# A change to a kernel

A Trainium2 kernel in Tile for eight cores. Each change is traced through the code before it is run; then its result is given, and at the end why.

## The inputs

From the reference program:

~~~python
D_MODEL = 1024
BATCH = 1
SEQ = 512
DEPTH = 2
CHUNK = 64
EPS = 1e-6
N_EVEN = (DEPTH + 1) // 2
N_ODD = DEPTH // 2
A_WIDTH = 512
A_BLOCKS = 8
A_BLOCK = A_WIDTH // A_BLOCKS
CONV_WIDTH = 4
RG_C = 8.0
B_HEADS = 8
B_HEAD_DIM = 64
B_WIDTH = B_HEADS * B_HEAD_DIM
LEFT_CHUNKS = 8
BAND = LEFT_CHUNKS + 1
REL_CLIP = 256
AB_IN = 2 * A_WIDTH + 3 * B_WIDTH
AB_MIX = A_WIDTH + B_WIDTH
C_HEADS = 8
C_DK = 128
C_DV = 128
C_WIDTH = C_HEADS * C_DK
C_IN = 2 * C_HEADS * C_DK + 2 * C_HEADS * C_DV
N_GROUPS = 4
EXPERTS_PER_GROUP = 8
N_EXPERTS = N_GROUPS * EXPERTS_PER_GROUP
TOP_K = 2
D_EXPERT = 512
MOE_BLOCK = 128
kernel_name = "hybrid_rglru_chunkattn_hgrn2_hmoe"
_drawn_inputs = setup_float32
def setup_float32(seed: int = 0) -> dict:
    key = jax.random.key(0)
    ks = jax.random.split(key, 24)
    def nrm(k, shape, scale):
        return jax.random.normal(k, shape, jnp.float32) * scale
    u = jax.random.uniform(ks[11], (N_EVEN, A_WIDTH), jnp.float32, minval=0.9, maxval=0.999)
    log_a = jnp.log(u) / RG_C
    rg_lambda = log_a - jnp.log(-jnp.expm1(log_a))
    return {
        "x": nrm(ks[0], (BATCH, SEQ, D_MODEL), 1.0),
        "norm_mix_g": 1.0 + nrm(ks[1], (DEPTH, D_MODEL), 0.02),
        "norm_ffn_g": 1.0 + nrm(ks[2], (DEPTH, D_MODEL), 0.02),
        "norm_final_g": 1.0 + nrm(ks[3], (D_MODEL,), 0.02),
        "ab_w_in": nrm(ks[4], (N_EVEN, D_MODEL, AB_IN), D_MODEL ** -0.5),
        "ab_conv_w": nrm(ks[5], (N_EVEN, CONV_WIDTH, A_WIDTH), CONV_WIDTH ** -0.5),
        "ab_conv_b": nrm(ks[6], (N_EVEN, A_WIDTH), 0.01),
        "rg_w_a": nrm(ks[7], (N_EVEN, A_BLOCKS, A_BLOCK, A_BLOCK), A_BLOCK ** -0.5),
        "rg_b_a": nrm(ks[8], (N_EVEN, A_WIDTH), 0.01),
        "rg_w_x": nrm(ks[9], (N_EVEN, A_BLOCKS, A_BLOCK, A_BLOCK), A_BLOCK ** -0.5),
        "rg_b_x": nrm(ks[10], (N_EVEN, A_WIDTH), 0.01),
        "rg_lambda": rg_lambda,
        "attn_rel_bias": nrm(ks[12], (N_EVEN, B_HEADS, 2 * REL_CLIP + 1), 0.1),
        "ab_w_out": nrm(ks[13], (N_EVEN, AB_MIX, D_MODEL), AB_MIX ** -0.5),
        "c_w_in": nrm(ks[14], (N_ODD, D_MODEL, C_IN), D_MODEL ** -0.5),
        "c_lb_logits": nrm(ks[15], (N_ODD + 1, C_WIDTH), 0.5),
        "c_norm_g": 1.0 + nrm(ks[16], (N_ODD, C_HEADS * C_DV), 0.02),
        "c_w_out": nrm(ks[17], (N_ODD, C_HEADS * C_DV, D_MODEL), (C_HEADS * C_DV) ** -0.5),
        "moe_router_group": nrm(ks[18], (DEPTH, D_MODEL, N_GROUPS), D_MODEL ** -0.5),
        "moe_router_expert": nrm(ks[19], (DEPTH, D_MODEL, N_EXPERTS), D_MODEL ** -0.5),
        "moe_w_gate": nrm(ks[20], (DEPTH, N_EXPERTS, D_MODEL, D_EXPERT), D_MODEL ** -0.5),
        "moe_w_up": nrm(ks[21], (DEPTH, N_EXPERTS, D_MODEL, D_EXPERT), D_MODEL ** -0.5),
        "moe_w_down": nrm(ks[22], (DEPTH, N_EXPERTS, D_EXPERT, D_MODEL), D_EXPERT ** -0.5),
    }
def setup_float32(seed=0):
    import zlib
    import numpy as np
    out = dict(_drawn_inputs(seed))
    spreads = {}
    factors = {'norm_final_g': 8.991, 'rg_b_a': 22.563, 'rg_b_x': 5.039, 'c_norm_g': 3.296}
    for name, (base, spread) in spreads.items():
        noise = np.random.default_rng([zlib.crc32(name.encode()), seed]).standard_normal(out[name].shape)
        drawn = base * np.exp(spread * noise) if base else spread * noise
        out[name] = __import__('jax').numpy.asarray(drawn.astype(out[name].dtype))
    for name, factor in factors.items():
        out[name] = (out[name] * factor).astype(out[name].dtype)
    return out
def setup_inputs():
    return {k: jnp.asarray(v).astype(jnp.bfloat16) for k, v in setup_float32(0).items()}
~~~

## The kernel

This version passes the check below. Parts that the changes do not touch are left out, as marked.

~~~python
import contextlib
import ml_dtypes
import numpy as np
import concourse.bass as bass
from concourse import mybir
from concourse.kernels.custom_comms import mesh
BF = mybir.dt.bfloat16
F32 = mybir.dt.float32
FR = mybir.dt.float32r
U8 = mybir.dt.uint8
I32 = mybir.dt.int32
ACT = mybir.ActivationFunctionType
OP = mybir.AluOpType
AX = mybir.AxisListType
G = [list(range(8))]
C8 = ("core_a", "core_b", "hbm")
CAP = 64
EPS = 1e-6
OVERFLOW = True
PACE = (2, 4, 0, 0)
def input_shard_spec():
    return {
        "ab_conv_w": (None, None, C8),
        "ab_conv_b": (None, C8),
        "rg_w_a": (None, C8, None, None),
        "rg_b_a": (None, C8),
        "rg_w_x": (None, C8, None, None),
        "rg_b_x": (None, C8),
        "rg_lambda": (None, C8),
        "attn_rel_bias": (None, C8, None),
        "ab_w_out": (None, None, C8),
        "c_lb_logits": (None, C8),
        "c_norm_g": (None, C8),
        "c_w_out": (None, None, C8),
        "moe_router_group": (None, C8, None),
        "moe_router_expert": (None, C8, None),
        "moe_w_gate": (None, C8, None, None),
        "moe_w_up": (None, C8, None, None),
        "moe_w_down": (None, C8, None, None),
    }
def const_table():
    p = np.arange(128)[:, None]
    f = np.arange(128)[None, :]
    ident = (p == f)
    anti = (p + f == 127)
    tri = (p < f)
    iota = np.broadcast_to(np.arange(1, CAP + 1)[None, :], (128, CAP))
    causal = (p <= f)
    tokpt = np.broadcast_to(np.stack([np.tile(p + 1, (1, 4)), np.broadcast_to(np.arange(4)[None, :], (128, 4))], axis=2).reshape(128, 8), (128, 8))
    return np.ascontiguousarray(np.concatenate([ident, anti, tri, causal, iota, tokpt], axis=1).astype(ml_dtypes.bfloat16))
def kernel(tc, ins, outs):
    with contextlib.ExitStack() as es:
        Kernel(tc, ins, outs, es).run()
class Kernel:
    def __init__(self, tc, ins, outs, es):
        self.tc, self.nc, self.ins, self.out = tc, tc.nc, ins, outs[0]
        self.cp = es.enter_context(tc.sbuf_pool(name="cp", bufs=1))
        self.wp = es.enter_context(tc.sbuf_pool(name="wp", bufs=4))
        self.ps = es.enter_context(tc.psum_pool(name="ps", bufs=8))
    fixed = None
    def bank(self, shape, dt=F32):
        if self.fixed:
            self.fixed.append(self.fixed.pop(0))
            b = self.fixed[0][:]
            n = int(np.prod(shape[1:]))
            b = (b if dt is F32 else b.bitcast(dt))[0:shape[0], 0:n]
            if len(shape) == 3:
                b = b.rearrange("p (a b) -> p a b", a=shape[1])
            if len(shape) == 4:
                b = b.rearrange("p (a b c) -> p a b c", a=shape[1], b=shape[2])
            return b
        return self.ps.tile(shape, dt, name="bank", tag="bank")
    @contextlib.contextmanager
    def exchange(self, *outs):
        with self.tc.collective(replica_groups=G, shared_outs=list(outs), sems=len(outs)) as cc:
            sems = list(cc.sems)
            def send(dst, src, **pattern):
                sem = sems.pop(0)
                inc = cc.remote_dma_broadcast_einops(dst, src, remote_sem=sem, **(pattern or {"repeat": "R p f -> S p R f"}))
                cc.wait_inc(sem, inc, acquire=[dst])
            yield send
    def table(self, name):
        return self.nc.scalar.preload_act_table_set(name)
    def after(self, inst, gate):
        info = mybir.DependencyInfo(mybir.DependencyClass.Sync, mybir.DependencyReason.DATA)
        self.tc.add_manual_dep(inst.ins, gate.ins.name, info, reason="pace")
    def run(self):
        with self.tc.manual_schedule(engines={mybir.EngineType.Activation}):
            self.body()
    def body(self):
        with self.stage("m0"):
            self.load_early()
            self.prep()
            mix = self.mixer0()
        with self.stage("e0"):
            h = self.moe(0, mix)
        with self.stage("m1"):
            mix = self.mixer1(h)
        with self.stage("e1"):
            self.moe(1, mix)
    @contextlib.contextmanager
    def stage(self, name):
        with self.tc.sbuf_pool(name=name, bufs=1, reuse_waits="tile") as self.sp:
            yield
    def load_early(self):
        nc, ins, cp, sp = self.nc, self.ins, self.cp, self.sp
        self.wif = sp.tile([128, 8, 320], FR, name="wif", tag="wif")
        self.xn = [sp.tile([128, 1024], BF, name="xn%d" % t, tag="x%d" % t) for t in range(4)]
        xv = ins["x"][0].rearrange("(t p) d -> p t d", p=128)
        tab = const_table()
        self.cb = cp.tile([128, tab.shape[1]], BF, name="cb")
        nc.scalar.dma_start(out=self.cb[:], in_=nc.inline_tensor(tab, name="cst_tab")[:, :])
        for t in range(4):
            nc.sync.dma_start(out=self.xn[t][:], in_=xv[:, t, :])
        self.rowsA = sp.tile([32, 128], BF, name="rowsA")
        nc.vector.memset(self.rowsA[:], 0.0)
        q = nc.scalar
        q.dma_start(out=self.rowsA[0:8, :], in_=ins["norm_mix_g"][0].rearrange("(k p) -> k p", p=128))
        ext = sp.tile([1, 640], BF, name="ext")
        q.dma_start(out=ext[0:1, 0:384], in_=ins["attn_rel_bias"][0, :, 129:513])
        g = nc.gpsimd
        self.spid = nc.sync.partition_id()
        self.vpid = nc.vector.partition_id()
        self.wi = sp.tile([128, 8, 320], BF, name="wi", tag="wi")
        wv = ins["ab_w_in"][0].rearrange("(k p) c -> p k c", p=128)
        for j in range(5):
            nc.sync.dma_start(out=self.wi[:, :, j * 64:(j + 1) * 64], in_=wv[:, :, bass.ds(self.spid * 64 + j * 512, 64)])
        q.dma_start(out=self.rowsA[8:12, 0:64], in_=ins["ab_conv_w"][0])
        q.dma_start(out=self.rowsA[12:13, 0:64], in_=ins["ab_conv_b"][:, :])
        q.dma_start(out=self.rowsA[13:14, 0:64], in_=ins["rg_lambda"][:, :])
        q.dma_start(out=self.rowsA[14:15, 0:64], in_=ins["rg_b_a"][:, :])
        g.dma_start(out=self.rowsA[14:15, 64:128], in_=ins["rg_b_x"][:, :])
        g.dma_start(out=self.rowsA[12:13, 64:128], in_=ins["ab_conv_b"][:, :])
        self.wgb = sp.tile([64, 2, 64], BF, name="wgb")
        g.dma_start(out=self.wgb[:, 0, :], in_=ins["rg_w_a"][0, 0])
        g.dma_start(out=self.wgb[:, 1, :], in_=ins["rg_w_x"][0, 0])
        g.tensor_copy(ext[0:1, 384:640], ext[0:1, 383:384].to_broadcast([1, 256]))
        extd = nc.dram_tensor("extd", [1, 640], BF)
        g.dma_start(out=extd[:, :], in_=ext[:])
        self.toep = sp.tile([128, 512], BF, name="toep")
        src = extd[0:1, 0:512]
        g.dma_start(out=self.toep[:], in_=bass.AP(src.tensor, src.offset, [[1, 128], [1, 512]]))
        self.rowsB = cp.tile([64, 128], BF, name="rowsB")
        nc.gpsimd.memset(self.rowsB[:], 0.0)
        g.dma_start(out=self.rowsB[0:16, :], in_=ins["norm_ffn_g"].rearrange("l (k p) -> (l k) p", p=128))
        g.dma_start(out=self.rowsB[16:24, :], in_=ins["norm_mix_g"][1].rearrange("(k p) -> k p", p=128))
        g.dma_start(out=self.rowsB[24:25, :], in_=ins["c_norm_g"][:, :])
        g.dma_start(out=self.rowsB[25:27, :], in_=ins["c_lb_logits"][:, :])
        self.wr = cp.tile([128, 2, 36], BF, name="wr")
        for l in range(2):
            g.dma_start(out=self.wr[:, l, 0:4], in_=ins["moe_router_group"][l])
            g.dma_start(out=self.wr[:, l, 4:36], in_=ins["moe_router_expert"][l])
        self.pieces = []
        self.wexp = []
        self.wo = [cp.tile([128, 8, 128], BF, name="wo%d" % l) for l in range(2)]
        self.wc = cp.tile([128, 8, 512], BF, name="wc")
        self.gfin = cp.tile([128, 128], BF, name="gfin")
        wv = ins["ab_w_out"][0]
        for h in range(2):
            self.piece(self.wo[0][64 * h:64 * h + 64], wv[512 * h:512 * h + 512, :].rearrange("(r p) m -> p r m", p=64))
        self.expert_pieces(0)
        wv = ins["c_w_in"][0].rearrange("(k p) c -> p k c", p=128)
        for j in (1, 0, 2, 3):
            self.piece(self.wc[:, :, j * 128:(j + 1) * 128], wv[:, :, bass.ds(self.spid * 128 + j * 1024, 128)])
        self.piece(self.wo[1][:], ins["c_w_out"][0].rearrange("(r p) m -> p r m", p=128))
        self.piece(self.gfin[:], ins["norm_final_g"][bass.ds(self.spid * 128, 128)].partition_broadcast(128))
    def piece(self, dst, src):
        self.pieces.append((dst, src))
    def expert_pieces(self, l, es=(0, 1, 2, 3)):
        ins, wp = self.ins, self.wp
        for e in es:
            wg = wp.tile([128, 8, 512], BF, name="wg")
            wu = wp.tile([128, 8, 512], BF, name="wu")
            wd = wp.tile([128, 4, 1024], BF, name="wd")
            for w, name in ((wg, "moe_w_gate"), (wu, "moe_w_up"), (wd, "moe_w_down")):
                v = ins[name][l, e].rearrange("(k p) f -> p k f", p=128)
                n = v.shape[1] // 2
                for h in range(2):
                    self.piece(w[:, h * n:(h + 1) * n, :], v[:, h * n:(h + 1) * n, :])
            self.wexp.append((wg, wu, wd))
    def fetch(self, n, gate=None):
        for _ in range(min(n, len(self.pieces))):
            dst, src = self.pieces.pop(0)
            d = self.nc.sync.dma_start(out=dst, in_=src)
            if gate is not None:
                self.after(d, gate)
    def prep(self):
        nc, cp, sp = self.nc, self.cp, self.sp
        cb = self.cb
        self.table("natural_log_exp_and_others")
        self.idb, self.anti, self.tri, self.iota = cb[:, 0:128], cb[:, 128:256], cb[:, 256:384], cb[:, 512:512 + CAP]
        self.hGh = [cp.tile([128, 8, 256], BF, name="hGh%d" % h) for h in range(2)]
        self.mixG = cp.tile([128, 2, 8, 256], BF, name="mixG")
        self.lgG = [cp.tile([128, 8, 74], F32, name="lgG%d" % h) for h in range(2)]
        self.onesb = cp.tile([128, 128], BF, name="onesb")
        nc.vector.memset(self.onesb[:], 1.0)
        self.tokpt = cb[:, 512 + CAP:520 + CAP].rearrange("p (t a) -> p t a", a=2)
        self.iotok = cp.tile([128, 512], mybir.dt.float16, name="iotok")
        one = sp.tile([128, 512], F32, name="one", tag="junk")
        nc.gpsimd.memset(one[:], 1.0)
        nc.vector.tensor_tensor_scan(self.iotok[:], one[:], one[:], 0.0, OP.mult, OP.add)
        self.eps = cp.tile([128, 1], F32, name="eps")
        nc.vector.memset(self.eps[:], EPS)
        self.idf = cp.tile([128, 128], F32, name="idf")
        nc.gpsimd.tensor_copy(self.idf[:], self.idb)
        self.causal_i = cp.tile([128, 128], I32, name="ci")
        nc.gpsimd.tensor_copy(self.causal_i[:], cb[:, 384:512])
        self.va = sp.tile([128, 32], F32, name="va")
    def prep_gates(self):
        nc, sp, va = self.nc, self.sp, self.va
        t = sp.tile([64, 8], F32, name="lamt")
        v = nc.vector
        lam = va[0:64, 13:14]
        v.tensor_scalar(t[:, 0:1], lam, -1.0, None, OP.mult)
        v.tensor_tensor(t[:, 0:1], t[:, 0:1], lam, OP.min)
        nc.scalar.activation(t[:, 1:2], t[:, 0:1], ACT.Exp)
        v = nc.vector
        v.tensor_scalar(t[:, 2:3], t[:, 1:2], 1.0, None, OP.add)
        nc.scalar.activation(t[:, 3:4], t[:, 2:3], ACT.Ln)
        v.tensor_scalar(t[:, 4:5], t[:, 2:3], -1.0, None, OP.add)
        v.tensor_scalar(t[:, 5:6], t[:, 4:5], 0.0, None, OP.is_equal)
        v.tensor_tensor(t[:, 3:4], t[:, 3:4], t[:, 5:6], OP.add)
        v.tensor_tensor(t[:, 4:5], t[:, 4:5], t[:, 5:6], OP.add)
        v.reciprocal(t[:, 4:5], t[:, 4:5])
        v.tensor_tensor(t[:, 3:4], t[:, 3:4], t[:, 4:5], OP.mult)
        v.tensor_tensor(t[:, 3:4], t[:, 3:4], t[:, 1:2], OP.mult)
        v.tensor_scalar(t[:, 6:7], lam, 0.0, None, OP.min)
        v.tensor_tensor(t[:, 6:7], t[:, 6:7], t[:, 3:4], OP.subtract)
        self.c8 = sp.tile([64, 2], F32, name="c8")
        v.tensor_scalar(self.c8[:, 0:1], t[:, 6:7], 4.0, None, OP.mult)
        v.tensor_scalar(self.c8[:, 1:2], t[:, 6:7], -4.0, None, OP.mult)
        self.hb = sp.tile([128, 1], F32, name="hb")
        v.tensor_scalar(self.hb[:], va[:, 14:15], 0.5, None, OP.mult)
        self.dconv = sp.tile([64, 4, 2, 64], FR, name="dconv")
        for j in range(4):
            v.tensor_scalar(self.dconv[:, j], self.idf[0:64, 0:64].unsqueeze(1).to_broadcast([64, 2, 64]), va[0:64, 8 + j:9 + j], None, OP.mult)
        self.wgr = sp.tile([64, 128], FR, name="wgr")
        v.tensor_copy(self.wgr[:], self.wgb[:].rearrange("p a b -> p (a b)"))
    def prep_late(self):
        nc, cp = self.nc, self.cp
        pv = self.bank([128, 64], BF)
        nc.tensor.transpose(pv[:], self.rowsB[:], self.idb[0:64, 0:64])
        vec = cp.tile([128, 64], F32, name="vec")
        self.vec = vec
        nc.vector.tensor_copy(vec[:], pv[:])
        self.wrf = cp.tile([128, 2, 36], F32, name="wrf")
        for l in range(2):
            nc.vector.tensor_scalar(self.wrf[:, l, :], self.wr[:, l, :], vec[:, bass.ds(self.vpid + 8 * l, 1)], None, OP.mult)
        lt = cp.tile([128, 8], F32, name="lbt")
        nc.vector.tensor_tensor(lt[:, 0:1], vec[:, 25:26], vec[:, 26:27], OP.subtract)
        nc.vector.tensor_scalar(lt[:, 0:1], lt[:, 0:1], 80.0, -80.0, OP.min, OP.max)
        nc.scalar.activation(lt[:, 1:2], lt[:, 0:1], ACT.Exp, scale=-1.0)
        nc.scalar.activation(lt[:, 4:5], lt[:, 1:2], ACT.Ln, bias=1.0)
        nc.vector.tensor_scalar(lt[:, 2:3], lt[:, 1:2], 1.0, None, OP.add)
        nc.vector.reciprocal(lt[:, 2:3], lt[:, 2:3])
        nc.vector.tensor_tensor(lt[:, 3:4], lt[:, 4:5], lt[:, 0:1], OP.add)
        nc.vector.tensor_scalar(lt[:, 3:4], lt[:, 3:4], -1.0, None, OP.mult)
        self.lb, self.lnk = lt[:, 2:3], lt[:, 3:4]
        self.gmix = cp.tile([128, 1], F32, name="gmix")
        nc.vector.tensor_copy(self.gmix[:], vec[:, bass.ds(self.vpid + 16, 1)])
    def rstd_of(self, ss, n, name):
        nc = self.nc
        o = self.cp.tile([128, n], F32, name="rstd_" + name)
        nc.scalar.activation(o[:], ss, ACT.Ln, scale=1.0 / 1024, bias=self.eps[:])
        nc.scalar.activation(o[:], o[:], ACT.Exp, scale=-0.5)
        return o
    def warm(self, n, gate=None):
        pw = self.bank([128, 480])
        for _ in range(n):
            i = self.nc.tensor.matmul(pw[:], lhsT=self.idb, rhs=self.cb[:, 0:480], start=True, stop=True)
            if gate is not None:
                info = mybir.DependencyInfo(mybir.DependencyClass.NoSync, mybir.DependencyReason.DATA)
                self.tc.add_manual_dep(i.ins, gate.ins.name, info, reason="order")
    def bcast_rows(self, rstd):
        nc, sp = self.nc, self.sp
        hl = sp.tile([128, 2, 4], BF, name="rhl")
        nc.vector.tensor_copy(hl[:, 0], rstd[:])
        nc.vector.tensor_tensor(hl[:, 1], rstd[:], hl[:, 0], OP.subtract)
        pb = self.bank([128, 512])
        for t in range(4):
            for j in range(2):
                nc.tensor.matmul(pb[:, t * 128:(t + 1) * 128], lhsT=hl[:, j, t:t + 1].to_broadcast([128, 128]), rhs=self.idb,
                                 start=j == 0, stop=j == 1)
        rb = sp.tile([128, 512], F32, name="rb")
        nc.scalar.copy(rb[:], pb[:])
        return rb
    def mixer0(self):
        nc, sp, va = self.nc, self.sp, self.va
        ss = sp.tile([128, 4], F32, name="ss0")
        junk = sp.tile([128, 1024], BF, name="junk", tag="junk")
        xT = sp.tile([128, 8, 512], FR, name="xT")
        for t in range(4):
            nc.scalar.activation(junk[:], self.xn[t][:], ACT.Square, accum_out=ss[:, t:t + 1])
            for h in range(2):
                pt = self.bank([128, 4, 128], BF)
                for k in range(4):
                    kk = h * 4 + k
                    nc.tensor.transpose(pt[:, k, :], self.xn[t][:, kk * 128:(kk + 1) * 128], self.idb)
                o = xT[:, h * 4:h * 4 + 4, t * 128:(t + 1) * 128]
                if h and t:
                    nc.scalar.copy(o, pt[:])
                else:
                    nc.vector.tensor_copy(o, pt[:])
        self.warm(15)
        pv = self.bank([128, 32], BF)
        nc.tensor.transpose(pv[:], self.rowsA[:], self.idb[0:32, 0:32])
        nc.vector.tensor_copy(va[:], pv[:])
        rstd = self.rstd_of(ss[:], 4, "a")
        for k in range(8):
            g = va[:, k:k + 1]
            nc.vector.tensor_scalar(self.wif[:, k, :], self.wi[:, k, :], g, None, OP.mult)
        wi = self.wif
        zA = self.bank([128, 512])
        zB = self.bank([128, 512])
        zV = self.bank([64, 512])
        for k in range(8):
            nc.tensor.matmul(zA[:], lhsT=wi[:, k, 0:128], rhs=xT[:, k, :], start=k == 0, stop=k == 7)
        rb = self.bcast_rows(rstd)
        for k in range(8):
            nc.tensor.matmul(zB[:], lhsT=wi[:, k, 128:256], rhs=xT[:, k, :], start=k == 0, stop=k == 7)
        self.prep_gates()
        self.fetch(16)
        xa = sp.tile([64, 515], FR, name="xa", tag="xa")
        nc.gpsimd.memset(xa[:, 0:3].bitcast(F32), 0.0)
        nc.vector.tensor_tensor(xa[:, 3:515], zA[0:64, :], rb[0:64, :], OP.mult)
        self.table("gelu_apprx_tanh_and_others")
        ga = sp.tile([64, 512], F32, name="ga", tag="ga")
        nc.vector.tensor_tensor(ga[:], zA[64:128, :], rb[64:128, :], OP.mult)
        gel = sp.tile([64, 512], F32, name="gel")
        nc.scalar.activation(gel[:], ga[:], ACT.Gelu_apprx_tanh)
        pc = self.bank([128, 512])
        for j in range(4):
            nc.tensor.matmul(pc[:], lhsT=self.dconv[:, j].rearrange("p a b -> p (a b)"), rhs=xa[:, j:j + 512], start=j == 0, stop=j == 3)
        for k in range(8):
            nc.tensor.matmul(zV[:], lhsT=wi[:, k, 256:320], rhs=xT[:, k, :], start=k == 0, stop=k == 7)
        qT = sp.tile([64, 512], FR, name="qT", tag="x0")
        kT = sp.tile([64, 512], FR, name="kT", tag="x1")
        nc.vector.scalar_tensor_tensor(qT[:], zB[0:64, :], 0.125, rb[0:64, :], OP.mult, OP.mult)
        nc.vector.tensor_tensor(kT[:], zB[64:128, :], rb[64:128, :], OP.mult)
        xc = sp.tile([128, 512], FR, name="xc", tag="x2")
        nc.scalar.activation(xc[:], pc[:], ACT.Identity, bias=va[:, 12:13])
        xcf = xc[:].bitcast(F32)
        pr = self.bank([128, 512])
        nc.tensor.matmul(pr[:], lhsT=self.wgr[:], rhs=xc[0:64, :], start=True, stop=True)
        th = sp.tile([128, 512], F32, name="th", tag="x3")
        nc.scalar.activation(th[:], pr[:], ACT.Tanh, scale=0.5, bias=self.hb[:])
        tt = sp.tile([64, 512], F32, name="ttanh", tag="ttanh")
        nc.scalar.activation(tt[:], th[0:64, :], ACT.Tanh, scale=self.c8[:, 1:2], bias=self.c8[:, 1:2])
        self.table("natural_log_exp_and_others")
        td = sp.tile([128, 128], BF, name="td")
        nc.gpsimd.memset(td[0:64, 0:64], -1e30)
        nc.scalar.copy(td[0:64, 64:128], self.toep[0:64, 64:128])
        nc.scalar.copy(td[64:128, :], self.toep[64:128, 0:128])
        vT = sp.tile([64, 512], BF, name="vT", tag="junk")
        nc.vector.tensor_tensor(vT[:], zV[:], rb[0:64, :], OP.mult)
        pvt = self.bank([128, 4, 64], BF)
        for t in range(4):
            nc.tensor.transpose(pvt[:, t, :], vT[:, t * 128:(t + 1) * 128], self.idb[0:64, 0:64])
        v = sp.tile([128, 4, 64], BF, name="v")
        nc.vector.tensor_copy(v[:], pvt[:])
        pSs = []
        for t in range(4):
            L = (t + 1) * 128
            pS = self.bank([128, 512])
            nc.tensor.matmul(pS[:, 0:L], lhsT=qT[:, t * 128:L], rhs=kT[:, 0:L], start=True, stop=False, skip_group_check=True)
            for k in range(t + 1):
                tp = td[:] if k == t else self.toep[:, (t - k) * 128:(t - k + 1) * 128]
                nc.tensor.matmul(pS[:, k * 128:(k + 1) * 128], lhsT=tp, rhs=self.anti, start=False, stop=k == t, skip_group_check=True)
            pSs.append(pS)
        a = sp.tile([64, 512], F32, name="a")
        l1 = sp.tile([64, 512], F32, name="l1", tag="wif")
        l2 = sp.tile([64, 512], F32, name="l2", tag="junk")
        ix = sp.tile([64, 512], F32, name="ix", tag="xa")
        hs = sp.tile([64, 512], F32, name="hs", tag="ga")
        mix = [self.cp.tile([128, 256], BF, name="mix%d" % h) for h in range(2)]
        P = sp.tile([128, 4, 512], BF, name="P", tag="wi")
        mx = sp.tile([128, 4, 4], F32, name="mx")
        py = self.bank([128, 512])
        for t in range(4):
            nc.vector.tensor_reduce(mx[:, t, 0:1], pSs[t][:, 0:(t + 1) * 128], AX.X, OP.max, negate=True)
        def exp_of(t):
            L = (t + 1) * 128
            nc.scalar.activation(P[:, t, 0:L], pSs[t][:, 0:L], ACT.Exp, bias=mx[:, t, 0:1], accum_out=mx[:, t, 1:2])
        def attend(t):
            L = (t + 1) * 128
            nc.vector.reciprocal(mx[:, t, 2:3], mx[:, t, 1:2])
            nc.vector.tensor_scalar(P[:, t, 0:L], P[:, t, 0:L], mx[:, t, 2:3], None, OP.mult)
            pT = self.bank([128, 4, 128], BF)
            for k in range(t + 1):
                nc.tensor.transpose(pT[:, k, :], P[:, t, k * 128:(k + 1) * 128], self.idb)
            PT = sp.tile([128, 4, 128], BF, name="PT", bufs=2)
            nc.vector.tensor_copy(PT[:, 0:t + 1, :], pT[:, 0:t + 1, :])
            for k in range(t + 1):
                self.last_mm = nc.tensor.matmul(py[64:128, t * 128:L], lhsT=v[:, k, :], rhs=PT[:, k, :], start=k == 0, stop=k == t)
        nc.vector.scalar_tensor_tensor(ix[:], th[64:128, :], 1.0, xcf[64:128, :], OP.add, OP.mult)
        nc.scalar.activation(l1[:], tt[:], ACT.Ln, scale=2.0)
        nc.scalar.activation(l2[:], tt[:], ACT.Ln, bias=1.0)
        nc.vector.tensor_tensor(l1[:], l1[:], l2[:], OP.subtract)
        nc.scalar.activation(a[:], th[0:64, :], ACT.Exp, scale=self.c8[:, 0:1], bias=self.c8[:, 0:1])
        exp_of(0)
        nc.scalar.activation(l1[:], l1[:], ACT.Exp, scale=0.5)
# ... lines 402 to 418 left out
        xres = self.cp.tile([128, 512], F32, name="xres", tag="xres")
        nc.gpsimd.tensor_copy(xres[:].unsqueeze(1), xT[:].bitcast(F32)[:, bass.ds(nc.gpsimd.partition_id(), 1), :])
        return mix, xres
    def moe(self, l, arg):
        nc, tc, cp, sp = self.nc, self.tc, self.cp, self.sp
# ... lines 424 to 427 left out
        hT = cp.tile([128, 512], F32, name="hT", tag="hT")
        mixG = [self.mixG[:, h] for h in range(2)]
        sq = cp.tile([128, 512], BF, name="sq")
        lgG, hGh, rstd = self.lgG, self.hGh, []
        lt = cp.tile([128, 4, 37], F32, name="lt")
        lgs = [cp.tile([128, 74], F32, name="lgs%d" % h) for h in range(2)]
        hb = [cp.tile([128, 2, 128], BF, name="hb%d" % h) for h in range(2)]
        hn = cp.tile([128, 512], F32, name="hn32", tag="xres") if last else None
        PEV = {mybir.EngineType.PE, mybir.EngineType.DVE}
# ... lines 437 to 472 left out
        s4 = sp.tile([128, 4, 8], F32, name="s4")
# ... lines 474 to 476 left out
        g4 = sp.tile([128, 4, 4], F32, name="g4")
        nc.vector.tensor_tensor(g4[:], gl, col(0).to_broadcast([128, 4, 4]), OP.subtract)
        oh = sp.tile([128, 4, 4], F32, name="oh")
        nc.vector.tensor_scalar(oh[:], g4[:], 0.0, -1e30, OP.is_lt, OP.mult)
        el = sp.tile([128, 4, 32], F32, name="el")
        nc.vector.tensor_tensor(el[:].rearrange("p t (g e) -> p t g e", g=4),
                                lt[:, :, 4:36].rearrange("p t (g e) -> p t g e", g=4),
                                oh[:].unsqueeze(3).to_broadcast([128, 4, 4, 8]), OP.add)
        nc.vector.tensor_reduce(col(2), el[:], AX.X, OP.max)
        o1 = sp.tile([128, 4, 32], F32, name="o1")
        nc.vector.tensor_tensor(o1[:], el[:], col(2).to_broadcast([128, 4, 32]), OP.is_equal)
        nc.vector.scalar_tensor_tensor(el[:].rearrange("p t e -> p (t e)"), o1[:].rearrange("p t e -> p (t e)"), -2e30,
                                       el[:].rearrange("p t e -> p (t e)"), OP.mult, OP.add)
        nc.vector.tensor_reduce(col(3), el[:], AX.X, OP.max)
        o2 = sp.tile([128, 4, 32], F32, name="o2")
        nc.vector.tensor_tensor(o2[:], el[:], col(3).to_broadcast([128, 4, 32]), OP.is_equal)
        mine = bass.ds(self.vpid * 4, 4)
        A = sp.tile([128, 4, 4], BF, name="A")
# ... lines 495 to 501 left out
        pos = sp.tile([128, 4, 4], F32, name="pos")
        i = nc.vector.scalar_tensor_tensor(pos[:], pp[:], 1.0, A[:], OP.add, OP.mult)
        self.fetch(3, i)
        S = self.slots(pos, hGh)
        tiG = cp.tile([128, 8, 2], F32, name="tiG")
        tail = {}
        def tokens():
            tail["ti"], i = self.slot_tokens(S)
            self.fetch(30 if last else 6, i)
            with self.exchange(tiG[:]) as send:
                send(tiG[:], tail["ti"][:])
        xg = self.dispatch(l, S, hGh, tokens)
        for h in range(2):
            nc.vector.tensor_tensor(g4[:, 2 * h:2 * h + 2, :], g4[:, 2 * h:2 * h + 2, :], rstd[h][:].unsqueeze(2).to_broadcast([128, 2, 4]), OP.mult)
        nc.scalar.activation(g4[:], g4[:], ACT.Exp)
        nc.vector.tensor_reduce(col(1), g4[:], AX.X, OP.add)
# ... lines 518 to 524 left out
        gt = sp.tile([128, 2, 4, 4], F32, name="gt")
        nc.vector.tensor_tensor(gt[:, 0], o1[:, :, mine], col(5).to_broadcast([128, 4, 4]), OP.mult)
        nc.vector.tensor_tensor(gt[:, 1], o2[:, :, mine], col(6).to_broadcast([128, 4, 4]), OP.mult)
        nc.vector.tensor_tensor(gt[:, 0], gt[:, 0], gt[:, 1], OP.add)
        ghl = sp.tile([128, 4, 8], BF, name="ghl")
        nc.vector.tensor_copy(ghl[:, :, 0:4], gt[:, 0])
        nc.vector.tensor_tensor(ghl[:, :, 4:8], gt[:, 0], ghl[:, :, 0:4], OP.subtract)
        Aall = sp.tile([128, 4, 32], BF, name="Aall")
        nc.vector.tensor_tensor(Aall[:], o1[:], o2[:], OP.add)
        PTG = sp.tile([128, 8, 1024], BF, name="PTG")
        YG = [sp.tile([128, 8, 128], BF, name="YG%d" % pr) for pr in range(2)]
        V = nc.vector
# ... lines 537 to 541 left out
        cnt = sp.tile([128, 1], I32, name="cnt")
# ... lines 543 to 546 left out
        def combine(s):
            for t in range(4 if last else 2):
                n = 128 if last else 256
                for r in range(8):
                    y, p = YG[s][:, r, :], PTG[:, r, s * 512 + t * n:s * 512 + (t + 1) * n]
                    nc.tensor.matmul(po[t][:], lhsT=p if last else y, rhs=y if last else p, start=s == 0 and r == 0, stop=s == 1 and r == 7)
        with tc.manual_schedule(engines=PEV):
            with self.exchange(YG[0][:]) as send:
                def spread(pr, r0, r1):
                    for r in range(r0, r1):
                        V.tensor_scalar(PTG[:, r, pr * 512:(pr + 1) * 512], self.iotok[:], tiG[:, r, pr:pr + 1], None, OP.is_equal)
                e.append(self.gate_up(l, 1, xg, not last))
                spread(0, 0, 8)
                if not last:
                    hTg = self.hTg = sp.tile([128, 512], F32, name="hTg")
                    V.tensor_scalar(hTg[:], hT[:], self.gmix[:], None, OP.mult)
                e.append(self.gate_up(l, 2, xg, not last))
                Y = self.down(e[:2], 0, gs)
# ... lines 565 to 570 left out
                Y = self.down(e[2:], 1, gs)
# ... lines 572 to 581 left out
        if not last:
            h2 = cp.tile([128, 512], F32, name="h2")
            h16 = cp.tile([128, 512], BF, name="h16")
# ... lines 585 to 589 left out
        h3 = sp.tile([128, 4, 128], F32, name="h3")
        pay = [sp.tile([128, 130], F32, name="pay%d" % h) for h in range(2)]
# ... lines 592 to 594 left out
        ob = sp.tile([128, 4, 1024], BF, name="ob")
        ov = self.out[0].rearrange("(t p) d -> p t d", p=128)
        payG = [sp.tile([128, 8, 130], F32, name="payG%d" % h) for h in range(2)]
        with self.exchange(payG[0][:], payG[1][:]) as send:
            for h in range(2):
# ... lines 600 to 602 left out
                nc.vector.tensor_tensor(pay[h][:, 0:128].bitcast(BF).rearrange("p (t d) -> p t d", t=2), h3[:, t2],
                                        self.gfin[:].unsqueeze(1).to_broadcast([128, 2, 128]), OP.mult)
                send(payG[h][:], pay[h][:])
        for h in range(2):
            st = sp.tile([128, 2], F32, name="st%d" % h)
# ... lines 608 to 617 left out
    def slots(self, pos, hG):
        nc = self.nc
        P = self.sp.tile([128, 4, 4, CAP], BF, name="Pd")
        for t in range(4):
            nc.vector.tensor_tensor(P[:, t], pos[:, t, :].unsqueeze(2).to_broadcast([128, 4, CAP]),
                                    self.iota.unsqueeze(1).to_broadcast([128, 4, CAP]), OP.is_equal)
        return P
    def dispatch(self, l, P, hGh, then=None):
        nc = self.nc
        xg = self.sp.tile([128, 8, 4 * CAP], BF, name="xg")
# ... lines 628 to 640 left out
    def slot_tokens(self, P):
        nc = self.nc
        w = 2 * CAP
        ti = self.sp.tile([128, 2], F32, name="ti")
        tp = self.sp.tile([128, 2, 2], F32, name="tp")
# ... lines 646 to 655 left out
    def slot_gates(self, P, ghl):
        nc = self.nc
        gs = self.sp.tile([128, 2, 8], F32, name="gs", bufs=2)
        gc = self.sp.tile([128, 2], F32, name="gc", bufs=2)
# ... lines 660 to 672 left out
    def slots_T(self, P):
        nc = self.nc
        w = 2 * CAP
        PT = self.sp.tile([128, 2, 512], BF, name="PTm")
        if w < 128:
            nc.vector.memset(PT[:], 0.0)
        for s in range(2):
            pt = self.bank([128, 512], BF)
            for t in range(4):
                nc.tensor.transpose(pt[0:w, t * 128:(t + 1) * 128], P[:, t, 2 * s:2 * s + 2].rearrange("p e s -> p (e s)"), self.idb)
            i = nc.scalar.copy(PT[0:w, s, :], pt[0:w, :])
        return PT, i
    def gate_up(self, l, e, xg, pace=False):
        nc, sp = self.nc, self.sp
        wg, wu, wd = self.wexp[l * 4 + e]
        pg = self.bank([128, 2, 4, CAP])
        sg = sp.tile([128, 4 * CAP], F32, name="sg", bufs=2)
        he = sp.tile([128, 4, CAP], BF, name="he", bufs=4)
# ... lines 691 to 700 left out
    def down(self, hes, pr, gc, name="Y"):
        nc = self.nc
        w = 2 * CAP
        Y = self.sp.tile([128, 8, 128], BF, name=name, bufs=2)
# ... lines 705 to 719 left out
    def beyond(self, l, cnt, pos, ghl, res, last):
        nc, tc = self.nc, self.tc
        if OVERFLOW:
            load = nc.values_load(cnt[0:1, 0:1], min_val=0, max_val=512)
            with tc.If(load > CAP):
                self.overflow(l, pos, ghl, res, last)
    def overflow(self, l, pos, ghl, res, last):
        nc, tc, sp, ins = self.nc, self.tc, self.sp, self.ins
# ... lines 728 to 730 left out
        with tc.For_i(0, 512 // CAP - 1):
            nc.vector.tensor_scalar(pos[:], pos[:], float(-CAP), None, OP.add)
            P = self.slots(pos, hGh)
            xg = self.dispatch(l, P, hGh)
            gc = self.slot_gates(P, ghl)
            PT, _ = self.slots_T(P)
# ... lines 737 to 759 left out
    def mixer1(self, arg):
        nc, sp, vec = self.nc, self.sp, self.vec
        hT, h16 = arg
        hGh = self.hGh
        sq = sp.tile([128, 512], BF, name="sq1")
        s1 = sp.tile([128, 4], F32, name="s1")
        sG = self.cp.tile([128, 8, 4], F32, name="sG")
# ... lines 767 to 778 left out
        def project_z(n, j, h):
            for k in range(8):
                i = nc.tensor.matmul(z[n][h][:], lhsT=wc[:, k, j * 128:(j + 1) * 128], rhs=hGh[h][:, k, :], start=k == 0, stop=k == 7)
            return i
        HALF = [slice(0, 256), slice(256, 512)]
        st = sp.tile([128, 4], F32, name="st1")
# ... lines 785 to 799 left out
        T = lambda n, dt=F32, shape=(128, 512): sp.tile(list(shape), dt, name=n)
        V, A, P = nc.vector, nc.scalar, nc.gpsimd
# ... lines 802 to 817 left out
        with self.tc.manual_schedule(engines={mybir.EngineType.DVE}):
# ... lines 819 to 831 left out
            for h, sl in enumerate(HALF):
# ... lines 833 to 835 left out
                V.tensor_tensor_scan(fl(b[:])[:, sl], rm[:, sl], lf[:, sl], 0.0, OP.mult, OP.add)
                i = V.tensor_tensor(ch(d[:, ts]), ch(b[:, ts]), mid.rearrange("p t c -> p (t c)").unsqueeze(2).to_broadcast([128, 8, 32]), OP.subtract)
                V.scalar_tensor_tensor(l1[:, sl], fl(d[:, ts]), -80.0, zf[:, sl], OP.max, OP.add)
                A.activation(fl(kh[:, ts]), l1[:, sl], ACT.Exp, scale=-1.0, bias=self.lnk)
                V.tensor_tensor(ga[:, ts, 10:14], b[:, ts, 3, 31:32].to_broadcast([128, 2, 4]), mid, OP.subtract)
                o = 0
                for r in range(3):
                    V.tensor_tensor(ga[:, ts, o:o + 3 - r], mid[:, :, r + 1:4], mid[:, :, r:r + 1].to_broadcast([128, 2, 3 - r]), OP.subtract)
                    o += 3 - r
                V.tensor_copy(ga[:, ts, 6:10], mid)
# ... lines 846 to 855 left out
            for h, sl in enumerate(HALF):
                ts = slice(2 * h, 2 * h + 2)
                two = range(2 * h, 2 * h + 2)
                for t in two:
                    V.tensor_tensor(ke[:, t], kh[:, t], ga[:, t, 10:14].unsqueeze(2).to_broadcast([128, 4, 32]), OP.mult)
                V.tensor_tensor(fl(qh[:, ts]), zq[:, sl], eq[:, sl], OP.mult)
                pk = self.bank([128, 2, 128], BF)
# ... lines 863 to 867 left out
                for t in two:
                    o = 0
                    for r in range(3):
                        V.tensor_tensor(qr[r][:, t], qh[:, t, r + 1:4], ga[:, t, o:o + 3 - r].unsqueeze(2).to_broadcast([128, 3 - r, 32]), OP.mult)
                        o += 3 - r
                    P.tensor_tensor(qs[:, t], qh[:, t], ga[:, t, 6:10].unsqueeze(2).to_broadcast([128, 4, 32]), OP.mult)
                    for r in range(4):
                        i = nc.tensor.matmul(pa[32 * r:32 * r + 32, t, 32 * r:32 * r + 32], lhsT=kh[:, t, r, :], rhs=qh[:, t, r, :], start=True, stop=True)
# ... lines 876 to 879 left out
                for r in range(4):
                    rs = slice(32 * r, 32 * r + 32)
                    if r < 3:
                        A.copy(Af[rs, ts, 32 * r + 32:128], pa[rs, ts, 32 * r + 32:128])
                    V.copy_predicated(Af[rs, ts, 32 * r:32 * r + 32], self.causal_i[rs, 32 * r:32 * r + 32].unsqueeze(1).to_broadcast([32, 2, 32]),
                                      pa[rs, ts, 32 * r:32 * r + 32])
                for t in two:
# ... lines 887 to 898 left out
            mix = [self.cp.tile([128, 256], BF, name="mix%d" % h) for h in range(2)]
            for h in range(2):
# ... lines 901 to 907 left out
                osq = sp.tile([128, 256], BF, name="osq%d" % h)
# ... lines 909 to 911 left out
                rl = sp.tile([128, 256], F32, name="rl%d" % h)
                A.activation(rl[:], pq[:], ACT.Ln, scale=1.0 / 128, bias=self.eps[:])
                A.activation(rl[:], rl[:], ACT.Exp, scale=-0.5)
                osb = sp.tile([128, 256], F32, name="osb%d" % h)
# ... lines 916 to 919 left out
~~~

## The check

Each version is built for the chip and then run in the instruction-level simulator with its race detector on. The run must end, and the outputs must be finite and agree with the reference within bounds. A version can fail by a data race, a semaphore race, a deadlock, NaN or inf, wrong values, a read of memory that it has not written, or a refusal by the build. The simulator fills memory that was never written with NaN and refuses most reads of bytes that still belong to an earlier tile. Tile gives a tile its slot at its first write; tiles of one tag take their slots in the order in which the code first writes them, while other ready work may be reordered; a deadlock over slots is found when the kernel is built. The race detector takes semaphore waits and drains, with what follows from them, as order. Queue order serves between TensorE's matmuls and transposes, except in the row-tile case below; on another engine it does not order a compute instruction's write after an earlier compute instruction's read, whatever the distance. It also counts as data races, when nothing orders them, two engines on one PSUM bank and 32-partition quadrant, reads included; two matmuls from different row tiles of one tiling mode into one bank and quadrant; and two Pool instructions in which different Q7 cores both read or both write the same 16 partitions, the cores being counted from each operand's start partition. A wait on an engine's compute instruction covers its earlier compute instructions. Most reads of SBUF or PSUM bytes last written under another tensor's name are refused, padding included.

## Change 1, to the kernel above

~~~diff
--- before.py
+++ after.py
@@ -196,9 +196,9 @@
         nc.vector.memset(self.onesb[:], 1.0)
         self.tokpt = cb[:, 512 + CAP:520 + CAP].rearrange("p (t a) -> p t a", a=2)
         self.iotok = cp.tile([128, 512], mybir.dt.float16, name="iotok")
-        one = sp.tile([128, 512], F32, name="one", tag="junk")
+        one = sp.tile([128, 1], F32, name="one")
         nc.gpsimd.memset(one[:], 1.0)
-        nc.vector.tensor_tensor_scan(self.iotok[:], one[:], one[:], 0.0, OP.mult, OP.add)
+        nc.vector.tensor_tensor_scan(self.iotok[:], one[:].to_broadcast([128, 512]), one[:].to_broadcast([128, 512]), 0.0, OP.mult, OP.add)
         self.eps = cp.tile([128, 1], F32, name="eps")
         nc.vector.memset(self.eps[:], EPS)
         self.idf = cp.tile([128, 128], F32, name="idf")
~~~

### Trace

1. The single hunk in `prep` alters two lines. `one` shrinks from [128, 512] F32 under tag "junk" to [128, 1] F32 under its own default tag "one" in pool `sp` (stage "m0", bufs=1). The scan's two inputs become `one[:].to_broadcast([128, 512])`, a step of 0 with count 512. Output `self.iotok` (fp16, [128, 512], pool `cp`) is unchanged. The "junk" tag loses its first user.

2. Values. `tensor_tensor_scan(out, a, b, 0.0, OP.mult, OP.add)` computes state = a[i]*state + b[i]. With a = b = 1: trip 0 gives 0*1+1 = 1; trip 1 gives 2; trip 255 gives 256; trip 511 gives 512. Every integer up to 2048 is exact in fp16. A step-0 operand delivers 1.0 on all 512 trips, so `iotok` is the same 1..512. `spread` compares it with `tiG`, whose tokens are numbered from 1, and that comparison is unaffected.

3. Who writes the operand bytes? `nc.gpsimd.memset(one[:], 1.0)` covers [128, 1], all 128 partitions and the only column. The broadcast reads column 0 alone. So no read reaches unwritten bytes, and none runs past the tile's row: step 0 stays on element 0.

4. Is the operand form legal? `to_broadcast` on a [P, 1] slice is used on VectorE inputs elsewhere: `col(2).to_broadcast([128, 4, 32])`, and on Pool, `ext[0:1, 383:384].to_broadcast([1, 256])`. Those are tensor_tensor and tensor_copy, not a scan, so they do not settle the scan by themselves. The Trainium skill's SBUF page describes an operand as a start address plus step/count pairs, with partitions from dim 0; a zero step in the free dimension fits that encoding. Dim 0 still steps one row of the tile, a row now being one element (the tile's own pitch). Could the scan's builder demand matching shapes? Both inputs present [128, 512], equal to the output's. Dtypes are F32, F32 and fp16 as before. The start partition is 0 for both inputs, so the quadrant hang condition is not met.

5. Ordering of the new access. The memset is on Pool and the scan on DVE; the dependency is on tile `one`, and the overlap of the [128, 1] write with the broadcast read is visible from the access patterns, since both name element 0 of each partition. Tile places the semaphore wait. The two inputs naming the same bytes are both reads in one instruction.

6. Tag "junk". Before: `one` (2048 bytes), then `junk` [128, 1024] BF (2048 bytes), `vT` [64, 512] BF, `l2` [64, 512] F32 (2048 bytes). After: `junk` is first, with the slot still 2048 bytes from `junk` and `l2`. First writes now go junk (ACT Square at t=0), vT, l2. Removing the earliest member only removes a release that `junk` waited for: the scan's read. Does any other thing depend on that wait? ACT is in manual order, and the Square at t=0 needs `self.xn[0]` by DMA and the slot. `ss` accumulates separately. No cycle can arise from one fewer slot dependency. Does `vT` on 64 partitions followed by `l2` matter? `l2` is written by `nc.scalar.activation(l2[:], ...)` before the subtraction; unchanged.

7. Is the name "one" taken by another tag in `sp`? The printed m0 code has `ones`-like names only as `self.onesb` in `cp`; no other "one" tile. Lines 402 to 418 of mixer0 are left out; a tile named "one" there cannot be ruled out, though nothing printed suggests it.

8. Space. The new tag adds 4 bytes of data, padded to at most 128 bytes per partition by the pool's rule, in stage m0 only. Whether m0 is that close to the limit cannot be formed from the omitted lines. Largest m0 items by bytes: `xT` 16384, `wif` 10240, `wi` 5120, `xn` four times 2048. The `cp` and `wp` pools are large: `wp` holds three tags of 8192 bytes times 4, 98304. The later stage e0 has `PTG` 16384, `xg` 4096, `YG` 4096 and `ob` in e1 of 8192; these are not touched. A growth of this size is small.

9. Race view of Pool neighbours. The memset of [128, 1] sits between Pool's DMA issues and `tensor_copy(self.idf[:], self.idb)`. Each starts at partition 0 over all 128, so core k handles its own sixteen partitions in each; no cross-core overlap, and the destinations differ.

10. Weighing. The riskiest new access is the scan's stride-0 read of `one`, closed by `nc.gpsimd.memset(one[:], 1.0)` over the same element and by presented shapes equal to the output's [128, 512]. The residual risk is a builder rule on scan operands. The forecast is that the version passes with identical values in `iotok`.

Verdict before the run: it passes the check (chance of passing: 93 in 100).

### Result

The version passed the check.

## Why change 1 passed

A near version was refused by the build:

~~~text
ValueError: Not enough space for pool "m0" with 63.375 kb per partition, max_allocated=0 in MemoryType.SB. There was 62.9375 kb per partition left
Pool allocated at kernel.py:125
~~~

From that version to this one:

~~~diff
--- before.py
+++ after.py
@@ -197,7 +197,7 @@
         self.tokpt = cb[:, 512 + CAP:520 + CAP].rearrange("p (t a) -> p t a", a=2)
         self.iotok = cp.tile([128, 512], mybir.dt.float16, name="iotok")
-        one = sp.tile([128, 512], F32, name="one")
+        one = sp.tile([128, 1], F32, name="one")
         nc.gpsimd.memset(one[:], 1.0)
-        nc.vector.tensor_tensor_scan(self.iotok[:], one[:], one[:], 0.0, OP.mult, OP.add)
+        nc.vector.tensor_tensor_scan(self.iotok[:], one[:].to_broadcast([128, 512]), one[:].to_broadcast([128, 512]), 0.0, OP.mult, OP.add)
         self.eps = cp.tile([128, 1], F32, name="eps")
         nc.vector.memset(self.eps[:], EPS)
~~~

Two things could have broken: the room in pool "m0" and the scan's step-0 inputs.

Space is the tighter one. Leaving tag "junk" gives `one` a slot of its own. The near version did that at full size, `one = sp.tile([128, 512], F32, name="one")`, which is 512 × 4 = 2048 bytes per partition. Its build asked for 63.375 KiB with 62.9375 left, so it was 448 bytes over. Taking those 2048 bytes away leaves 61.375 KiB, that is, 1600 bytes free. This version's `one = sp.tile([128, 1], F32, name="one")` holds 4 bytes, and even padded to 128 it fits. The rule is the message's: a pool must fit in what is left of the partition. In the kernel before the change, `tag="junk"` protected the full-size tile, because `junk` and `l2` need a 2048-byte slot anyway.

The scan stays right because `nc.gpsimd.memset(one[:], 1.0)` writes the one element per partition that both `one[:].to_broadcast([128, 512])` inputs repeat. The state counts 1 to 512, each exact in fp16, so `iotok` is unchanged. The pass shows that the builder and simulator accept the zero step on a scan; a chip was not run.

The trace in hindsight. The forecast was right. Steps 2, 3 and 5 decided the values, the written bytes and the order; step 8 decided the space only by the small growth. One wording in step 4 is false: `col(2)` is not a [P, 1] slice, since `nc.vector.tensor_reduce(col(2), el[:], AX.X, OP.max)` writes four values per partition into it and it is broadcast to [128, 4, 32]; the step-0 form it was cited for is the same, and nothing turned on it. The numbers recount: 8 × 512 × 4 = 16384 for `xT`, 8 × 320 × 4 = 10240 for `wif`, 3 × 8192 × 4 = 98304 for `wp`. Step 8 left the margin open, and the near run puts it at 1600 bytes against its 128. Step 7 rested on left-out lines of mixer0 and step 4 left a builder rule on scans open; the pass settles both for this build.

To carry over. When a tile leaves a shared tag, count its new slot in full against the pool's room; when it also shrinks to a broadcast column, check that the column is written on every partition read and that the repeated value gives the same result.
